# A change to a kernel

A Trainium2 kernel in Tile. Each change is traced through the code before it is run; then its result is given, and at the end why.

## The inputs

From the reference program:

~~~python
D_MODEL = 1024
BATCH = 1
SEQ = 512
DEPTH = 2
HEAD_DIM = 64
N_SLOTS = D_MODEL // HEAD_DIM
SB_HEADS = N_SLOTS // 2
SB_WIDTH = SB_HEADS * HEAD_DIM
DIFF_HEADS = N_SLOTS // 4
DIFF_VDIM = 2 * HEAD_DIM
DIFF_WIDTH = DIFF_HEADS * DIFF_VDIM
DIFF_QK_WIDTH = DIFF_HEADS * 2 * HEAD_DIM
EVEN_IN = 3 * SB_WIDTH + 2 * DIFF_QK_WIDTH + DIFF_WIDTH
DIL_HEADS = N_SLOTS
ODD_IN = 3 * DIL_HEADS * HEAD_DIM
DIL_BRANCHES = ((128, 1), (512, 4), (2048, 16))
W_MAX = 2048
Q_BLOCK = 128
NUM_BUCKETS = 32
MAX_DISTANCE = 128
D_FF = 4 * D_MODEL
PLE_DIM = 256
N_EVEN = (DEPTH + 1) // 2
N_ODD = DEPTH // 2
NORM_EPS = 1e-6
SUBLN_EPS = 1e-5
NEG = -1e30
kernel_name = "hybrid_stickbreak_diff_dilated_trunk"
_drawn_inputs = setup_inputs
def setup_inputs(seed: int = 0) -> dict:
    key = jax.random.key(seed)
    ks = jax.random.split(key, 24)
    nrm = jax.random.normal
    f32 = jnp.float32
    D = D_MODEL
    return {
        "x": nrm(ks[0], (BATCH, SEQ, D), f32),
        "p": nrm(ks[1], (DEPTH, BATCH, SEQ, PLE_DIM), f32),
        "t5_table": 0.5 * nrm(ks[2], (NUM_BUCKETS, N_SLOTS), f32),
        "w_in_even": nrm(ks[3], (N_EVEN, D, EVEN_IN), f32) * D ** -0.5,
        "w_out_even": nrm(ks[4], (N_EVEN, SB_WIDTH + DIFF_WIDTH, D), f32) * (SB_WIDTH + DIFF_WIDTH) ** -0.5,
        "lambda_q1": 0.1 * nrm(ks[5], (N_EVEN, HEAD_DIM), f32),
        "lambda_k1": 0.1 * nrm(ks[6], (N_EVEN, HEAD_DIM), f32),
        "lambda_q2": 0.1 * nrm(ks[7], (N_EVEN, HEAD_DIM), f32),
        "lambda_k2": 0.1 * nrm(ks[8], (N_EVEN, HEAD_DIM), f32),
        "subln_g": 1.0 + 0.02 * nrm(ks[9], (N_EVEN, DIFF_VDIM), f32),
        "w_in_odd": nrm(ks[10], (N_ODD, D, ODD_IN), f32) * D ** -0.5,
        "w_out_odd": nrm(ks[11], (N_ODD, DIL_HEADS * HEAD_DIM, D), f32) * (DIL_HEADS * HEAD_DIM) ** -0.5,
        "norm_mix_g": 1.0 + 0.02 * nrm(ks[12], (DEPTH, D), f32),
        "norm_mlp_g": 1.0 + 0.02 * nrm(ks[13], (DEPTH, D), f32),
        "w_mlp_up": nrm(ks[14], (DEPTH, D, D_FF), f32) * D ** -0.5,
        "w_mlp_down": nrm(ks[15], (DEPTH, D_FF, D), f32) * D_FF ** -0.5,
        "norm_ple_g": 1.0 + 0.02 * nrm(ks[16], (DEPTH, D), f32),
        "w_ple_gate": nrm(ks[17], (DEPTH, D, D), f32) * D ** -0.5,
        "w_ple_proj": nrm(ks[18], (DEPTH, PLE_DIM, D), f32) * PLE_DIM ** -0.5,
        "final_norm_g": 1.0 + 0.02 * nrm(ks[19], (D,), f32),
    }
def setup_inputs(seed=0):
    import zlib
    import numpy as np
    out = dict(_drawn_inputs(seed))
    spreads = {}
    factors = {'lambda_q1': 8.0,
     'lambda_k2': 2.956,
     'subln_g': 5.209,
     'norm_mix_g': 2.82,
     'norm_mlp_g': 2.744,
     'norm_ple_g': 8.0,
     'final_norm_g': 2.841}
    for name, (base, spread) in spreads.items():
        noise = np.random.default_rng([zlib.crc32(name.encode()), seed]).standard_normal(out[name].shape)
        drawn = base * np.exp(spread * noise) if base else spread * noise
        out[name] = __import__('jax').numpy.asarray(drawn.astype(out[name].dtype))
    for name, factor in factors.items():
        out[name] = (out[name] * factor).astype(out[name].dtype)
    return out
~~~

## The kernel

This version passes the check below.

~~~python
import math
from contextlib import ExitStack
import numpy as np
import concourse.bass as bass
import concourse.tile as tile
from concourse import mybir
from concourse.masks import make_identity
from concourse._compat import with_exitstack
F32 = mybir.dt.float32
F32R = mybir.dt.float32r
I32 = mybir.dt.int32
AF = mybir.ActivationFunctionType
ALU = mybir.AluOpType
AX = mybir.AxisListType
P = 128
D = 1024
S = 512
KT = D // P
QT = S // P
HD = 64
FF = 4 * D
PLE = 256
DEPTH = 2
NORM_EPS = 1e-6
SUBLN_EPS = 1e-5
LAMBDA_INIT = 0.8 - 0.6 * math.exp(-0.3 * 0)
BIG = 1e30
UL = 640
WARM = 16
PVLAG = 1
GROUPS = ((2, 3, 0, 1), (0, 1, 2, 3))
def _bucket(dist):
    n = np.maximum(dist, 0)
    nf = np.maximum(n, 1).astype(np.float32)
    large = 16 + (np.log(nf / np.float32(16)) / np.float32(math.log(8.0)) * np.float32(16)).astype(np.int32)
    return np.where(n < 16, n, np.minimum(large, 31))
def _consts():
    d = np.arange(UL) - P
    onehot = np.zeros((32, UL), np.float32)
    b = _bucket(d)
    onehot[b, np.arange(UL)] = 1.0
    offs = np.zeros((2, UL), np.float32)
    cnt = (
        ((d >= 0) & (d <= 128)).astype(np.int64)
        + ((d >= 0) & (d <= 512) & (d % 4 == 0))
        + ((d >= 0) & (d <= 2048) & (d % 16 == 0))
    )
    offs[0] = np.where(d >= 0, 0.0, BIG)
    offs[1] = np.where(cnt > 0, -np.log(np.maximum(cnt, 1)), BIG)
    return onehot, offs
@with_exitstack
def trunk(
    ctx: ExitStack,
    tc: tile.TileContext,
    xT, pT, gvec, t5_table, lambdas, w_in, w_outa, w_outb, w_up, w_down, w_gate, w_proj,
    final_norm_g, onehot, offs, out,
):
    nc = tc.nc
    uid = [0]
    def nm(s):
        uid[0] += 1
        return f"{s}_{uid[0]}"
    cpool = ctx.enter_context(tc.tile_pool(name="cpool", bufs=1))
    dpool = ctx.enter_context(tc.tile_pool(name="dpool", bufs=1, space=bass.MemoryType.DRAM))
    wpool = ctx.enter_context(tc.tile_pool(name="wpool", bufs=2))
    apool = ctx.enter_context(tc.tile_pool(name="apool", bufs=8))
    spool = ctx.enter_context(tc.tile_pool(name="spool", bufs=8))
    psum = ctx.enter_context(tc.tile_pool(name="psum", bufs=2, space=bass.MemoryType.PSUM))
    def const(shape, name, dtype=F32):
        return cpool.tile(shape, dtype, tag=name, name=name)
    T_BUFS = {"e": 4, "tmp": 1}
    def t2k(tag, pool=None):
        return (pool or spool).tile([P, S], F32, tag=tag, name=nm(tag), bufs=T_BUFS.get(tag, 2))
    def col(name="c"):
        return spool.tile([P, 1], F32, tag="col", name=nm(name), bufs=24)
    PS_BUFS = {"mm": 4, "sc": 2, "tp": 1, "pv": 1}
    def ps(tag):
        return psum.tile([P, S], F32, tag=tag, name=nm(tag), bufs=PS_BUFS[tag])
    wide = ["mm", "mm", "mm", "mm", "sc", "sc", "tp", "pv"]
    wide_i = [0]
    def ps_wide():
        t = ps(wide[wide_i[0] % 8])
        wide_i[0] += 1
        return t
    lo_eng = [nc.gpsimd]
    def wload(src):
        raw = wpool.tile([P, src.shape[-1]], F32, tag="raw", name=nm("raw"), bufs=2)
        nc.sync.dma_start(raw, src)
        return raw
    def wsplit(raw, i, nk, n, pool=None):
        bufs = 3 if pool is None else 4
        hi = (pool or wpool).tile([P, nk, n], F32R, tag="wh", name=nm("wh"), bufs=bufs)
        lo = (pool or wpool).tile([P, nk, n], F32R, tag="wl", name=nm("wl"), bufs=bufs)
        src = raw[:, i * nk * n:(i + 1) * nk * n].rearrange("p (k c) -> p k c", k=nk)
        nc.scalar.activation(hi, src, AF.Copy)
        lo_eng[0].tensor_tensor(lo, src, hi.bitcast(F32), op=ALU.subtract)
        return hi, lo
    def block(src, nk, n):
        raw = wload(src)
        return [wsplit(raw, i, nk, n) for i in range(src.shape[-1] // (nk * n))]
    def mm3(acc, lh, ll, rh, rl, start, stop):
        nc.tensor.matmul(acc, lh, rh, start=start, stop=False)
        nc.tensor.matmul(acc, lh, rl, start=False, stop=False)
        nc.tensor.matmul(acc, ll, rh, start=False, stop=stop)
    def lin(acc, wh, wl, ahl, k0, nk, start=True, stop=True):
        for k in range(nk):
            ah, al = ahl[k0 + k]
            mm3(acc, wh[:, k], wl[:, k], ah, al, start and k == 0, stop and k == nk - 1)
    def lin_units(accs, ws, ahl, k0, nk, outer):
        pairs = [(i, k) for k in range(nk) for i in range(len(accs))] if outer else \
            [(i, k) for i in range(len(accs)) for k in range(nk)]
        for i, k in pairs:
            ah, al = ahl[k0 + k]
            mm3(accs[i], ws[i][0][:, k], ws[i][1][:, k], ah, al, k == 0, k == nk - 1)
            yield 2.0
    def run(units):
        for _ in units:
            pass
    def interleave(units, total, steps):
        spent, at = 0.0, 0
        for cost in units:
            spent += cost
            while at < len(steps) and at * total < spent * len(steps):
                steps[at]()
                at += 1
        for step in steps[at:]:
            step()
    def split_tile(src, scale=None, bufs=8):
        hi = apool.tile([P, S], F32R, tag="hi", name=nm("hi"), bufs=bufs)
        lo = apool.tile([P, S], F32R, tag="lo", name=nm("lo"), bufs=bufs)
        if scale is None:
            nc.scalar.activation(hi, src, AF.Copy)
            nc.vector.tensor_tensor(lo, src, hi.bitcast(F32), op=ALU.subtract)
        else:
            nc.scalar.activation(hi, src, AF.Copy, scale=scale)
            nc.vector.scalar_tensor_tensor(lo, src, scale, hi.bitcast(F32), op0=ALU.mult, op1=ALU.subtract)
        return hi, lo
    ident = const([P, P], "ident")
    make_identity(nc, ident)
    ones_d = const([P, P], "ones_d")
    nc.vector.memset(ones_d, 1.0 / D)
    eps_n = const([P, 1], "eps_n")
    nc.vector.memset(eps_n, NORM_EPS)
    eps_s = const([P, 1], "eps_s")
    nc.vector.memset(eps_s, SUBLN_EPS)
    sbmask = const([P, P], "sbmask")
    nc.gpsimd.memset(sbmask, 0.0)
    nc.gpsimd.affine_select(
        out=sbmask, in_=sbmask, compare_op=ALU.is_gt, fill=-BIG, base=0,
        pattern=[[-1, P]], channel_multiplier=1,
    )
    def rsqrt(y, t, mean, eps, eps_t, scale=1.0, tables=None):
        ln = nc.scalar.activation(y, mean, AF.Ln, bias=eps_t, scale=scale)
        if tables is not None:
            order(ln.ins, tables)
        nc.scalar.activation(y, y, AF.Exp, scale=-0.5)
        nc.vector.tensor_tensor(t, y, y, op=ALU.mult)
        nc.vector.scalar_tensor_tensor(t, mean, eps / scale, t, op0=ALU.add, op1=ALU.mult)
        nc.vector.scalar_tensor_tensor(y, t, 3.0 / scale, y, op0=ALU.subtract, op1=ALU.mult)
    def use_tables(after):
        ins = nc.scalar.preload_act_table_set("natural_log_exp_and_others").ins
        for a in after:
            order(ins, a)
        return ins
    def order(later, earlier):
        tc.add_manual_dep(
            later, earlier.name,
            mybir.DependencyInfo(mybir.DependencyClass.NoSync, mybir.DependencyReason.DATA),
            reason="activation tables")
    class Norm:
        def __init__(self, kind, layer):
            self.kind, self.layer, self.hl, self.acc = kind, layer, {}, None
        def done(self, k, stats=True):
            self.hl[k] = split_tile(h[k], gcol(self.kind, self.layer, k))
            if stats:
                self.stats(k)
        def stats(self, k):
            if self.acc is None:
                self.acc = t2k("rstd")
                nc.scalar.activation(self.acc, h[k], AF.Square)
            else:
                sq = t2k("e")
                nc.scalar.activation(sq, h[k], AF.Square)
                nc.vector.tensor_tensor(self.acc, self.acc, sq, op=ALU.add)
        def finish(self, tables=None):
            mp = ps("tp")
            nc.tensor.matmul(mp, ones_d, self.acc, start=True, stop=True)
            rsqrt(self.acc, t2k("e"), mp, NORM_EPS, eps_n, tables=tables)
            return self.acc
        def parts(self):
            return [self.hl[k] for k in range(KT)]
    def newton(y, x, t):
        nc.vector.tensor_tensor(t, y, y, op=ALU.mult)
        nc.vector.scalar_tensor_tensor(t, t, -0.5, x, op0=ALU.mult, op1=ALU.mult)
        nc.vector.scalar_tensor_tensor(y, t, 1.5, y, op0=ALU.add, op1=ALU.mult)
    def rsqrt_cols(dst, x, t):
        nc.vector.tensor_scalar(dst.bitcast(I32), x.bitcast(I32), 1, None, op0=ALU.arith_shift_right)
        nc.vector.tensor_scalar(
            dst.bitcast(I32), dst.bitcast(I32), -1, 0x5F3759DF, op0=ALU.mult, op1=ALU.add)
        for _ in range(3):
            newton(dst, x, t)
    def tok_cols(rstd):
        rp = ps("tp")
        for t in range(QT):
            nc.tensor.transpose(rp[:, t * P:(t + 1) * P], rstd[:, t * P:(t + 1) * P], ident)
        rc = spool.tile([P, QT], F32, tag="rcol", name=nm("rcol"), bufs=2)
        nc.vector.tensor_scalar(rc, rp.rearrange("p (t c) -> p t c", c=P)[:, :, 0], -0.5, None, op0=ALU.mult)
        return rc
    h = [const([P, S], f"h{k}") for k in range(KT)]
    gcols = const([P, 49], "gcols")
    gsub = const([P, 1], "gsub")
    neglam = const([P, 1], "neglam")
    def gcol(kind, layer, k):
        j = 16 * kind + 8 * layer + k
        return gcols[:, j:j + 1]
    nc.scalar.preload_act_table_set("natural_log_exp_and_others")
    warm = ps("mm")
    for _ in range(WARM):
        nc.tensor.matmul(warm[:, 0:P], ident, ident, start=True, stop=True)
    norm = Norm(0, 0)
    raw0 = wpool.tile([P, 2 * KT * P], F32, tag="raw", name=nm("raw"), bufs=2)
    nc.sync.dma_start(gcols, gvec)
    for k in range(KT):
        nc.sync.dma_start(h[k], xT[k])
        if k in (0, 3):
            half = slice(0, KT * P) if k == 0 else slice(KT * P, 2 * KT * P)
            nc.sync.dma_start(raw0[:, half], w_in[0, 0, :, half])
    blk0 = []
    for k in range(KT):
        norm.done(k, stats=False)
        if k in (0, 3):
            lo_eng[0] = nc.vector
            blk0.append(wsplit(raw0, len(blk0), KT, P))
            lo_eng[0] = nc.gpsimd
    for k in range(KT):
        norm.stats(k)
    urow = dpool.tile([2, 16, UL], F32, tag="urow", name="urow")
    def prepare():
        a, b, c, d = (t2k("e") for _ in range(4))
        lamt = t2k("tmp")[:, 0:4 * HD].rearrange("p (j c) -> p j c", j=4)
        nc.sync.dma_start(d[0:32, 384:400], t5_table)
        nc.sync.dma_start(a[0:32], onehot[:, 0:512])
        nc.sync.dma_start(d[0:32, 0:128], onehot[:, 512:640])
        for l, m in enumerate((b, c)):
            nc.sync.dma_start(m[0:16], bass.AP(tensor=offs.tensor, offset=offs.offset + l * UL, ap=[[0, 16], [1, 512]]))
        nc.sync.dma_start(
            d[0:16, 128:384].rearrange("p (l c) -> p l c", l=2),
            bass.AP(tensor=offs.tensor, offset=offs.offset + 512, ap=[[0, 16], [UL, 2], [1, 128]]))
        nc.sync.dma_start(lamt, bass.AP(tensor=lambdas.tensor, offset=lambdas.offset, ap=[[0, P], [HD, 4], [1, HD]]))
        for c0, src, offm in ((0, a[0:32], (b[0:16], c[0:16])),
                              (512, d[0:32, 0:128], (d[0:16, 128:256], d[0:16, 256:384]))):
            up = ps("sc")[0:16, 0:src.shape[-1]]
            nc.tensor.matmul(up, d[0:32, 384:400], src, start=True, stop=True)
            for l in range(2):
                nc.vector.scalar_tensor_tensor(offm[l], up, -1.0, offm[l], op0=ALU.mult, op1=ALU.add)
                nc.sync.dma_start(urow[l, :, c0:c0 + src.shape[-1]], offm[l])
        nc.vector.tensor_tensor(lamt[:, 0:2, :], lamt[:, 0:2, :], lamt[:, 2:4, :], op=ALU.mult)
        lsum = const([P, 2], "lsum")
        nc.vector.reduce_sum(lsum, lamt[:, 0:2, :], axis=AX.X)
        nc.scalar.activation(lsum, lsum, AF.Exp)
        nc.vector.tensor_tensor(neglam, lsum[:, 1:2], lsum[:, 0:1], op=ALU.subtract)
        nc.vector.tensor_scalar(neglam, neglam, -LAMBDA_INIT, None, op0=ALU.add)
        nc.vector.tensor_scalar(gsub, gcols[:, 48:49], -0.5 * (D // P) * (1.0 - LAMBDA_INIT), None, op0=ALU.mult)
    def mixer(layer, norm, nxt):
        st = ExitStack()
        mpool = st.enter_context(tc.tile_pool(name=f"mpool{layer}", bufs=2))
        NSLOT = 13
        pth = [mpool.tile([P, NSLOT, P], F32R, tag=f"pth{i}", name=nm("pth"), bufs=1) for i in range(2)]
        ptl = [mpool.tile([P, NSLOT, P], F32R, tag=f"ptl{i}", name=nm("ptl"), bufs=1) for i in range(2)]
        for t in pth + ptl:
            nc.gpsimd.memset(t[:, 11, :].bitcast(F32), 0.0)
        pt_i = [0]
        ahl = norm.parts()
        stat = {}
        def statistics():
            stat["rstd"] = norm.finish(use_tables(sig_tail) if layer else None)
            stat["rcol"] = tok_cols(stat["rstd"])
        nblk = [0]
        def next_block():
            nblk[0] += 1
            return w_in[layer, nblk[0] - 1]
        first = []
        oT = [mpool.tile([P, S], F32, tag=f"o{k}", name=nm("o"), bufs=1) for k in range(KT)]
        def project(g, cur):
            kind = "dil" if layer else ("sb" if g < 2 else "diff")
            start = not first
            first.append(g)
            v = mpool.tile([P, QT, 512], F32R, tag="v", name=nm("v"), bufs=2)
            def values():
                raw = wload(next_block())
                accs = [ps_wide() if start else ps("mm") for _ in range(QT)]
                for half in range(2):
                    wh, wl = wsplit(raw, half, 4, 256)
                    for t in range(QT):
                        for k in range(4):
                            ah, al = ahl[4 * half + k]
                            tk = slice(t * P, (t + 1) * P)
                            mm3(accs[t][:, 0:256], ah[:, tk], al[:, tk], wh[:, k], wl[:, k],
                                half == 0 and k == 0, half == 1 and k == 3)
                            yield 1.0
                        if half == 1:
                            evacuate_values(t, accs[t])
            def evacuate_values(t, acc):
                sc = stat["rcol"][:, t:t + 1]
                if kind == "diff":
                    src = acc[:, 0:256]
                    vh, vl = v[:, t, 0:256], v[:, t, 256:512]
                else:
                    src = acc[:, 0:256].rearrange("p (a c) -> p a c", a=4)
                    vv = v[:, t, :].rearrange("p (a b c) -> p a b c", a=4, b=2)
                    vh, vl = vv[:, :, 0, :], vv[:, :, 1, :]
                nc.scalar.activation(vh, src, AF.Copy, scale=sc)
                nc.vector.scalar_tensor_tensor(vl, src, sc, vh.bitcast(F32), op0=ALU.mult, op1=ALU.subtract)
            heads = []
            def queries_keys():
                qscale = -0.5 * HD ** -0.5 if kind == "sb" else 0.5 * HD ** -0.5
                qk = []
                for isq in (True, False):
                    src = next_block()
                    blk = blk0 if isq and start and not layer else block(src, KT, P)
                    accs = [ps_wide() if start else ps("mm") for _ in range(2)]
                    if start:
                        yield from lin_units(accs, blk, ahl, 0, KT, True)
                        if isq:
                            statistics()
                        for i, acc in enumerate(accs):
                            evacuate(isq, i, acc, qk, qscale)
                    else:
                        for i, acc in enumerate(accs):
                            yield from lin_units([acc], [blk[i]], ahl, 0, KT, False)
                            evacuate(isq, i, acc, qk, qscale)
            def evacuate(isq, i, acc, qk, qscale):
                rstd = stat["rstd"]
                f = t2k("tmp")
                if isq:
                    nc.vector.scalar_tensor_tensor(f, acc, qscale, rstd, op0=ALU.mult, op1=ALU.mult)
                    q1 = [mpool.tile([P, S], F32R, tag="q1", name=nm("q1"), bufs=6) for _ in range(2)]
                    q2 = [mpool.tile([P, S], F32R, tag="q2", name=nm("q2"), bufs=6) for _ in range(2)]
                    for s in range(2):
                        a = slice(64 * s, 64 * s + 64)
                        b = slice(64 - 64 * s, 128 - 64 * s)
                        nc.scalar.activation(q1[s][a], f[a], AF.Copy)
                        nc.scalar.activation(q1[s][b], f[a], AF.Copy)
                        nc.vector.tensor_tensor(q2[s][a], f[a], q1[s][a].bitcast(F32), op=ALU.subtract)
                        nc.vector.tensor_tensor(q2[s][b], f[a], q1[s][a].bitcast(F32), op=ALU.subtract)
                    qk.append((q1, q2))
                else:
                    nc.vector.scalar_tensor_tensor(f, acc, -0.5, rstd, op0=ALU.mult, op1=ALU.mult)
                    kk = [mpool.tile([P, S], F32R, tag="kk", name=nm("kk"), bufs=6) for _ in range(2)]
                    for s in range(2):
                        a = slice(64 * s, 64 * s + 64)
                        b = slice(64 - 64 * s, 128 - 64 * s)
                        nc.scalar.activation(kk[s][a], f[a], AF.Copy)
                        nc.vector.tensor_tensor(kk[s][b], f[a], kk[s][a].bitcast(F32), op=ALU.subtract)
                    for s in range(2):
                        heads.append((qk[i][0][s], qk[i][1][s], kk[s]))
            cur.extend((g, kind, v, heads))
            if start:
                wide_i[0] = 0
                yield from queries_keys()
                yield from values()
            else:
                yield from values()
                yield from queries_keys()
        def scores(hd, i):
            q1, q2, kk = hd
            n = max(256, P * (i + 1))
            sp = ps("sc")
            qs = slice(i * P, (i + 1) * P)
            nc.tensor.matmul(sp[:, 0:n], q1[:, qs], kk[:, 0:n], start=True, stop=False)
            nc.tensor.matmul(sp[:, 0:n], q2[:, qs], kk[:, 0:n], start=False, stop=True)
            return sp
        def load_bias(slot):
            bt = mpool.tile([P, S], F32, tag="bias", name=nm("bias"), bufs=2)
            src = bass.AP(tensor=urow.tensor, offset=urow.offset + (layer * 16 + slot) * UL + 1, ap=[[1, P], [1, S]])
            nc.sync.dma_start(bt, src)
            return bt
        def soft(hd, bt, i):
            n = P * (i + 1)
            sp = scores(hd, i)
            e = t2k("e")
            mn, s, r = col("mn"), col("s"), col("r")
            nc.vector.tensor_tensor_reduce(
                e[:, 0:n], sp[:, 0:n], bt[:, 0:n][:, ::-1], op0=ALU.add, op1=ALU.min,
                scale=1.0, scalar=3e38, accum_out=mn)
            nc.scalar.activation(e[:, 0:n], e[:, 0:n], AF.Exp, scale=-1.0, bias=mn, accum_out=s)
            nc.vector.reciprocal(r, s)
            return e, r
        def transpose_in(e, i, pt):
            n = P * (i + 1)
            tp = ps("tp")
            for j in range(i + 1):
                nc.tensor.transpose(tp[:, j * P:(j + 1) * P], e[:, j * P:(j + 1) * P], ident)
            src = tp[:, 0:n].rearrange("p (j c) -> p j c", c=P)
            dh = pth[pt][:, i:i + 3 * i + 1:3, :]
            dl = ptl[pt][:, i:i + 3 * i + 1:3, :]
            nc.scalar.activation(dh, src, AF.Copy)
            nc.vector.tensor_tensor(dl, src, dh.bitcast(F32), op=ALU.subtract)
        def pv(parts):
            op = ps("pv")
            nmm = len(parts) * QT
            c = 0
            for j in range(QT):
                s0, q0 = (11, 256) if j == 3 else (4 * j, P * j)
                for stat, pt in parts:
                    mov = pt[:, s0:3 * j + 4, :].rearrange("p a b -> p (a b)")
                    nc.tensor.matmul(op[:, q0:S], stat(j), mov, start=c == 0, stop=c == nmm - 1)
                    c += 1
            return op
        def attend(g, kind, v, heads):
            LAG = 2
            nh = 2 if kind == "diff" else 4
            pts = [(pt_i[0] + x) % 2 for x in range(nh)]
            pt_i[0] += nh
            bias, ready = {}, {}
            def weights(x, i):
                n = P * (i + 1)
                if kind == "diff":
                    if i == 0:
                        slot = 8 + 2 * (2 * (g - 2) + x)
                        bias[x] = [load_bias(slot + m) for m in range(2)]
                    e0, r0 = soft(heads[2 * x], bias[x][0], i)
                    e1, r1 = soft(heads[2 * x + 1], bias[x][1], i)
                    nc.vector.tensor_scalar(e1[:, 0:n], e1[:, 0:n], r1, neglam, op0=ALU.mult, op1=ALU.mult)
                    nc.vector.scalar_tensor_tensor(
                        e0[:, 0:n], e0[:, 0:n], r0, e1[:, 0:n], op0=ALU.mult, op1=ALU.add)
                    return e0
                if kind == "dil":
                    if i == 0:
                        bias[x] = load_bias(4 * g + x)
                    e, r = soft(heads[x], bias[x], i)
                    nc.vector.tensor_scalar(e[:, 0:n], e[:, 0:n], r, None, op0=ALU.mult)
                    return e
                sp = scores(heads[x], i)
                dg = slice(i * P, (i + 1) * P)
                nc.vector.tensor_tensor(sp[:, dg], sp[:, dg], sbmask, op=ALU.add)
                e = t2k("e")
                kp = t2k("e")
                nc.scalar.activation(e[:, 0:n], sp[:, 0:n], AF.Sigmoid)
                sg = nc.scalar.activation(kp[:, 0:n], sp[:, 0:n], AF.Sigmoid, scale=-1.0)
                sig_tail[:] = [sg.ins]
                kr = kp[:, 0:n][:, ::-1]
                nc.vector.tensor_tensor_scan(kr, kr, kr, 1.0, op0=ALU.mult, op1=ALU.bypass)
                nc.vector.tensor_tensor(e[:, 0:n - 1], e[:, 0:n - 1], kp[:, 1:n], op=ALU.mult)
                return e
            def combine(x):
                hi, lo = pth[pts[x]], ptl[pts[x]]
                if kind == "diff":
                    vh = lambda j: v[:, j, P * x:P * x + P]
                    vl = lambda j: v[:, j, 256 + P * x:256 + P * x + P]
                    op = pv([(vh, hi), (vh, lo), (vl, hi)])
                    o = oT[2 * g + x]
                    nc.scalar.activation(o, op, AF.Copy)
                    return
                vs = lambda j: v[:, j, P * x:P * x + P]
                op = pv([(vs, hi), (vs, lo)])
                a = slice(64 * (x % 2), 64 * (x % 2) + 64)
                b = slice(64 - 64 * (x % 2), 128 - 64 * (x % 2))
                o = oT[2 * g + x // 2]
                nc.scalar.activation(o[a], op[b], AF.Copy)
                nc.vector.tensor_tensor(o[a], op[a], o[a], op=ALU.add)
            def subnorm(x):
                o = oT[2 * g + x]
                sq, rs = t2k("tmp2"), t2k("tmp2")
                nc.scalar.activation(sq, o, AF.Square)
                mp = ps("pv")
                nc.tensor.matmul(mp, ones_d, sq, start=True, stop=True)
                rsqrt(rs, sq, mp, SUBLN_EPS, eps_s, scale=float(D // P))
                nc.vector.scalar_tensor_tensor(o, o, gsub, rs, op0=ALU.mult, op1=ALU.mult)
            def step(n):
                if n < QT * nh:
                    ready[n] = weights(n // QT, n % QT)
                m = n - LAG
                if 0 <= m < QT * nh:
                    transpose_in(ready.pop(m), m % QT, pts[m // QT])
                m = n - LAG - PVLAG
                if m >= 0 and m % QT == QT - 1 and m // QT < nh:
                    combine(m // QT)
                    if kind == "diff":
                        subnorm(m // QT)
            return [(lambda n=n: step(n)) for n in range(QT * nh + LAG + PVLAG)]
        groups = GROUPS[layer]
        tiles = [2 * g + d for g in groups for d in range(2)]
        ohl = []
        def out_first():
            ohl.extend(split_tile(oT[k]) for k in tiles[0:6])
            for c in range(4):
                for i, ws in enumerate(block(w_outa[layer, c], 6, P)):
                    acc = ps("mm")
                    yield from lin_units([acc], [ws], ohl, 0, 6, False)
                    nc.vector.tensor_tensor(h[2 * c + i], h[2 * c + i], acc, op=ALU.add)
        cur = []
        run(project(groups[0], cur))
        if layer == 0:
            prepare()
        for g in groups[1:]:
            steps = attend(*cur)
            cur = []
            interleave(project(g, cur), 96.0, steps)
        interleave(out_first(), 96.0, attend(*cur))
        ohl += [split_tile(oT[k]) for k in tiles[6:8]]
        for c, (wh, wl) in enumerate(block(w_outb[layer], 2, 512)):
            for i in range(4):
                acc = ps_wide()
                cs = slice(i * P, (i + 1) * P)
                lin(acc, wh[:, :, cs], wl[:, :, cs], ohl, 6, 2)
                nc.vector.tensor_tensor(h[4 * c + i], h[4 * c + i], acc, op=ALU.add)
                nxt.done(4 * c + i)
        st.close()
    def mlp(layer, fpool, norm, nxt):
        ahl = norm.parts()
        rstd = None
        NCH = 4
        for ch in range(NCH):
            uhl = []
            for c in range(4):
                blk = block(w_up[layer, 4 * ch + c], KT, P)
                accs = [ps_wide() for _ in range(2)]
                run(lin_units(accs, blk, ahl, 0, KT, ch == 0 and c == 0))
                if rstd is None:
                    rstd = norm.finish(use_tables(sig_tail) if layer == 0 else None)
                for acc in accs:
                    u = t2k("u", fpool)
                    nc.vector.scalar_tensor_tensor(u, acc, 0.0, rstd, op0=ALU.max, op1=ALU.mult)
                    nc.scalar.activation(u, u, AF.Square, scale=0.5)
                    uh = fpool.tile([P, S], F32R, tag="uh", name=nm("uh"), bufs=12)
                    ul = fpool.tile([P, S], F32R, tag="ul", name=nm("ul"), bufs=12)
                    nc.scalar.activation(uh, u, AF.Copy)
                    nc.vector.tensor_tensor(ul, u, uh.bitcast(F32), op=ALU.subtract)
                    uhl.append((uh, ul))
            for c in range(4):
                blk = block(w_down[layer, 4 * ch + c], KT, P)
                for i in range(2):
                    acc = ps_wide()
                    lin(acc, blk[i][0], blk[i][1], uhl, 0, KT)
                    nc.vector.tensor_tensor(h[2 * c + i], h[2 * c + i], acc, op=ALU.add)
                    if ch == NCH - 1:
                        nxt.done(2 * c + i)
    def ple_input(layer, fpool):
        phl = []
        for k in range(2):
            pf = fpool.tile([P, S], F32, tag=f"pf{k}", name=nm("pf"), bufs=1)
            nc.sync.dma_start(pf, pT[layer, k])
            hi = fpool.tile([P, S], F32R, tag=f"ph{k}", name=nm("ph"), bufs=1)
            lo = fpool.tile([P, S], F32R, tag=f"pl{k}", name=nm("pl"), bufs=1)
            nc.scalar.activation(hi, pf, AF.Copy)
            nc.vector.tensor_tensor(lo, pf, hi.bitcast(F32), op=ALU.subtract)
            phl.append((hi, lo))
        return phl
    def ple_proj(layer, fpool):
        phl = ple_input(layer, fpool)
        pj = []
        for c, (wh, wl) in enumerate(block(w_proj[layer], 2, 512)):
            for i in range(4):
                acc = ps_wide()
                sl = slice(i * P, (i + 1) * P)
                for k in range(2):
                    if layer < DEPTH - 1:
                        mm3(acc, wh[:, k, sl], wl[:, k, sl], phl[k][0], phl[k][1], k == 0, k == 1)
                    else:
                        mm3(acc, phl[k][0][:, sl], phl[k][1][:, sl], wh[:, k], wl[:, k], k == 0, k == 1)
                t = fpool.tile([P, S], F32, tag=f"pj{4 * c + i}", name=nm("pj"), bufs=1)
                nc.scalar.activation(t, acc, AF.Copy)
                pj.append(t)
        return pj
    def ple_t(layer, fpool, pj, norm, nxt):
        ahl = norm.parts()
        for c in range(4):
            blk = block(w_gate[layer, c], KT, P)
            accs = [ps_wide() for _ in range(2)]
            run(lin_units(accs, blk, ahl, 0, KT, c == 0))
            if c == 0:
                rstd = norm.finish()
            for i, acc in enumerate(accs):
                k = 2 * c + i
                gt = t2k("gt", fpool)
                nc.vector.tensor_tensor(gt, acc, rstd, op=ALU.mult)
                sg = nc.scalar.activation(gt, gt, AF.Sigmoid, scale=-0.5)
                sig_tail[:] = [sg.ins]
                nc.vector.tensor_tensor(gt, gt, pj[k], op=ALU.mult)
                nc.vector.tensor_tensor(h[k], h[k], gt, op=ALU.add)
                nxt.done(k)
    def ple_final(layer, fpool, pj, norm):
        gb = fpool.tile([P, D], F32, tag="gb", name=nm("gb"), bufs=1)
        nc.sync.dma_start(gb, bass.AP(tensor=final_norm_g.tensor, offset=final_norm_g.offset, ap=[[0, P], [1, D]]))
        ahl = norm.parts()
        hk = []
        for t in range(QT):
            ht = fpool.tile([P, D], F32, tag=f"ht{t}", name=nm("ht"), bufs=1)
            for c in range(2):
                tp = ps("tp")
                for k in range(4):
                    nc.tensor.transpose(tp[:, k * P:(k + 1) * P], h[4 * c + k][:, t * P:(t + 1) * P], ident)
                nc.vector.tensor_copy(ht[:, 512 * c:512 * c + 512], tp)
            hk.append(ht)
        ssq = [fpool.tile([P, 3], F32, tag=f"ssq{t}", name=nm("ssq"), bufs=1) for t in range(QT)]
        done = []
        def finish(t, r, after=None):
            cp = nc.scalar.activation(hk[t][:, 0:512], hk[t][:, 0:512], AF.Copy, scale=r)
            nc.sync.dma_start(out[0, t * P:(t + 1) * P, 0:512], hk[t][:, 0:512])
            sc = nc.vector.scalar_tensor_tensor(
                hk[t][:, 512:1024], hk[t][:, 512:1024], r, gb[:, 512:1024], op0=ALU.mult, op1=ALU.mult)
            if after:
                order(cp.ins, after[0].ins)
                order(sc.ins, after[1].ins)
            nc.sync.dma_start(out[0, t * P:(t + 1) * P, 512:1024], hk[t][:, 512:1024])
        for c in range(2):
            gw = []
            for half in range(2):
                raw = wload(w_gate[layer, 2 * c + half])
                for b in range(2):
                    gw.append(wsplit(raw, b, 2, 512, pool=fpool))
            parts = [[(0, 512)]] * QT if c == 0 else [[(0, 512)]] * (QT - 1) + [[(0, 256), (256, 256)]]
            accs = [[ps_wide() for _ in pt] for pt in parts]
            def contract(t, b, i):
                tk = slice(t * P, (t + 1) * P)
                c0, n = parts[t][i]
                wh, wl = gw[b]
                for k in range(2):
                    ah, al = ahl[2 * b + k]
                    mm3(accs[t][i][:, 0:n], ah[:, tk], al[:, tk], wh[:, k, c0:c0 + n], wl[:, k, c0:c0 + n],
                        b == 0 and k == 0, b == 3 and k == 1)
            if c == 0:
                for b in range(4):
                    for t in range(QT):
                        contract(t, b, 0)
                    if b == 1:
                        rcol = tok_cols(norm.finish())
            for t in range(QT):
                last = c == 1 and t == QT - 1
                for i, (c0, n) in enumerate(parts[t]):
                    if c == 1:
                        for b in range(4):
                            contract(t, b, i)
                    gt = t2k("gt", fpool)[:, 0:n]
                    hs = hk[t][:, 512 * c + c0:512 * c + c0 + n]
                    sg = nc.scalar.activation(gt, accs[t][i][:, 0:n], AF.Sigmoid, scale=rcol[:, t:t + 1])
                    nc.vector.tensor_tensor(gt, gt, pj[4 * c + t][:, c0:c0 + n], op=ALU.mult)
                    ad = nc.vector.tensor_tensor(hs, hs, gt, op=ALU.add)
                    nc.scalar.activation(gt, hs, AF.Square, accum_out=ssq[t][:, c + i:c + i + 1])
                if c == 0:
                    nc.gpsimd.tensor_tensor(hk[t][:, 0:512], hk[t][:, 0:512], gb[:, 0:512], op=ALU.mult)
                    continue
                m, r, w = (spool.tile([P, 1], F32, tag="fin", name=nm("fin"), bufs=6) for _ in range(3))
                sq = ssq[t]
                nc.vector.tensor_tensor(m, sq[:, 0:1], sq[:, 1:2], op=ALU.add)
                nc.vector.tensor_scalar(m, m, 1.0 / D, NORM_EPS, op0=ALU.mult, op1=ALU.add)
                if last:
                    tables = use_tables([sg.ins])
                    ln = nc.scalar.activation(r, sq[:, 2:3], AF.Ln, scale=1.0 / D, bias=m)
                    order(ln.ins, tables)
                    nc.scalar.activation(r, r, AF.Exp, scale=-0.5)
                    nc.vector.scalar_tensor_tensor(m, sq[:, 2:3], 1.0 / D, m, op0=ALU.mult, op1=ALU.add)
                    newton(r, m, w)
                else:
                    rsqrt_cols(r, m, w)
                done.append((t, r))
                if t < QT - 2:
                    finish(*done.pop())
        for t, r in done[::-1]:
            finish(t, r, None if t == QT - 1 else (sg, ad))
    sig_tail = []
    for layer in range(DEPTH):
        n_mlp, n_ple, n_next = Norm(1, layer), Norm(2, layer), Norm(0, layer + 1)
        mixer(layer, norm, n_mlp)
        with tc.tile_pool(name=f"ppool{layer}", bufs=1) as ppool:
            lo_eng[0] = nc.vector
            pj = ple_proj(layer, ppool)
            with tc.tile_pool(name=f"fpool{layer}", bufs=1) as fpool:
                mlp(layer, fpool, n_mlp, n_ple)
            with tc.tile_pool(name=f"gpool{layer}", bufs=1) as gpool:
                if layer < DEPTH - 1:
                    ple_t(layer, gpool, pj, n_ple, n_next)
                else:
                    ple_final(layer, gpool, pj, n_ple)
        norm = n_next
        lo_eng[0] = nc.gpsimd
def _pack(w, rows, c0, n, subs, split_rows=False):
    t = np.stack([w[r * P:(r + 1) * P, c0:c0 + n] for r in rows], axis=1)
    if split_rows:
        t = t.reshape(P, subs, len(rows) // subs, n)
    else:
        t = t.reshape(P, len(rows), subs, n // subs).transpose(0, 2, 1, 3)
    return t.reshape(P, -1)
def _feeds(a):
    tiles = [[2 * g + d for g in gs for d in range(2)] for gs in GROUPS]
    all8 = range(KT)
    w_in = []
    for layer, w in enumerate((a["w_in_even"][0], a["w_in_odd"][0])):
        blocks = []
        for j, g in enumerate(GROUPS[layer]):
            if layer:
                q, k, v = 256 * g, D + 256 * g, 2 * D + 256 * g
            elif g < 2:
                q, k, v = 256 * g, 512 + 256 * g, 1024 + 256 * g
            else:
                q, k, v = 1536 + 256 * (g - 2), 2048 + 256 * (g - 2), 2560 + 256 * (g - 2)
            qk = [_pack(w, all8, c, 256, 2) for c in (q, k)]
            vv = [_pack(w, all8, v, 256, 2, True)]
            blocks += vv + qk if j else qk + vv
        w_in.append(blocks)
    w_out = (a["w_out_even"][0], a["w_out_odd"][0])
    up, down, gate, proj = (a[n] for n in ("w_mlp_up", "w_mlp_down", "w_ple_gate", "w_ple_proj"))
    layers = range(DEPTH)
    gs = [a[n].reshape(DEPTH * KT, P) for n in ("norm_mix_g", "norm_mlp_g", "norm_ple_g")] + [a["subln_g"]]
    onehot, offs = _consts()
    feeds = {
        "xT": a["x"][0].T.reshape(KT, P, S),
        "pT": a["p"][:, 0].transpose(0, 2, 1).reshape(DEPTH, 2, P, S),
        "gvec": np.concatenate(gs, axis=0).T,
        "t5_table": a["t5_table"],
        "lambdas": np.concatenate([a[n] for n in ("lambda_q1", "lambda_q2", "lambda_k1", "lambda_k2")], axis=0),
        "w_in": np.array(w_in),
        "w_outa": np.array([[_pack(w_out[l], tiles[l][:6], 256 * c, 256, 2) for c in range(4)] for l in layers]),
        "w_outb": np.array([_pack(w_out[l], tiles[l][6:], 0, D, 2) for l in layers]),
        "w_up": np.array([[_pack(up[l], all8, 256 * c, 256, 2) for c in range(16)] for l in layers]),
        "w_down": np.array([[_pack(down[l], range(8 * ch, 8 * ch + 8), 256 * c, 256, 2)
                             for ch in range(4) for c in range(4)] for l in layers]),
        "w_gate": np.array([[_pack(gate[0], all8, 256 * c, 256, 2) for c in range(4)],
                            [_pack(gate[1], range(4 * hf, 4 * hf + 4), 512 * c, 512, 2, True)
                             for c in range(2) for hf in range(2)]]),
        "w_proj": np.array([_pack(proj[l], range(2), 0, D, 2) for l in layers]),
        "final_norm_g": a["final_norm_g"],
        "onehot": onehot,
        "offs": offs,
    }
    return {n: np.ascontiguousarray(v) for n, v in feeds.items()}
_OUTS = [((1, S, D), "float32")]
def kernel(**inputs):
    import concourse.bacc as _bacc
    import concourse.tile as _tile
    from concourse.bass_utils import run_bass_kernel_spmd as _run
    nc = _bacc.Bacc("TRN2", target_bir_lowering=False, num_devices=1)
    arrays, args = {}, []
    for name, a in _feeds({n: np.asarray(v) for n, v in inputs.items()}).items():
        arrays[f"in_{name}_dram"] = a
        args.append(nc.dram_tensor(f"in_{name}_dram", a.shape, mybir.dt.from_np(a.dtype), kind="ExternalInput").ap())
    for i, (shape, dtype) in enumerate(_OUTS):
        dt = mybir.dt.from_np(np.dtype(dtype))
        args.append(nc.dram_tensor(f"out_{i}_dram", shape, dt, kind="ExternalOutput").ap())
    with _tile.TileContext(nc) as tc:
        trunk(tc, *args)
    r = _run(nc, [arrays], core_ids=[0])
    return r.results[0]["out_0_dram"]
~~~

## The check

Each version is built for the chip and then run in the instruction-level simulator with its race detector on. The run must end, and the outputs must be finite and agree with the reference within bounds. A version can fail by a data race, a semaphore race, a deadlock, NaN or inf, wrong values, a read of memory that it has not written, or a refusal by the build. The simulator fills memory that was never written with NaN and refuses most reads of bytes that still belong to an earlier tile. Tile gives a tile its slot at its first write; tiles of one tag take their slots in the order in which the code first writes them, while other ready work may be reordered; a deadlock over slots is found when the kernel is built.

## Change 1, to the kernel above

~~~diff
--- before.py
+++ after.py
@@ -69,8 +69,8 @@
     def const(shape, name, dtype=F32):
         return cpool.tile(shape, dtype, tag=name, name=name)
     T_BUFS = {"e": 4, "tmp": 1}
-    def t2k(tag, pool=None):
-        return (pool or spool).tile([P, S], F32, tag=tag, name=nm(tag), bufs=T_BUFS.get(tag, 2))
+    def t2k(tag, pool=None, dtype=F32):
+        return (pool or spool).tile([P, S], dtype, tag=tag, name=nm(tag), bufs=T_BUFS.get(tag, 2))
     def col(name="c"):
         return spool.tile([P, 1], F32, tag="col", name=nm(name), bufs=24)
     PS_BUFS = {"mm": 4, "sc": 2, "tp": 1, "pv": 1}
@@ -139,6 +139,8 @@
     make_identity(nc, ident)
     ones_d = const([P, P], "ones_d")
     nc.vector.memset(ones_d, 1.0 / D)
+    ones_r = const([P, P], "ones_r", F32R)
+    nc.vector.tensor_copy(ones_r, ones_d)
     eps_n = const([P, 1], "eps_n")
     nc.vector.memset(eps_n, NORM_EPS)
     eps_s = const([P, 1], "eps_s")
@@ -184,7 +186,11 @@
                 nc.vector.tensor_tensor(self.acc, self.acc, sq, op=ALU.add)
         def finish(self, tables=None):
             mp = ps("tp")
-            nc.tensor.matmul(mp, ones_d, self.acc, start=True, stop=True)
+            hi, lo = t2k("e", dtype=F32R), t2k("e", dtype=F32R)
+            nc.scalar.activation(hi, self.acc, AF.Copy)
+            nc.vector.tensor_tensor(lo, self.acc, hi.bitcast(F32), op=ALU.subtract)
+            nc.tensor.matmul(mp, ones_r, hi, start=True, stop=False)
+            nc.tensor.matmul(mp, ones_r, lo, start=False, stop=True)
             rsqrt(self.acc, t2k("e"), mp, NORM_EPS, eps_n, tables=tables)
             return self.acc
         def parts(self):
@@ -222,13 +228,13 @@
     nc.sync.dma_start(gcols, gvec)
     for k in range(KT):
         nc.sync.dma_start(h[k], xT[k])
-        if k in (0, 3):
+        if k in (0, 1):
             half = slice(0, KT * P) if k == 0 else slice(KT * P, 2 * KT * P)
             nc.sync.dma_start(raw0[:, half], w_in[0, 0, :, half])
     blk0 = []
     for k in range(KT):
         norm.done(k, stats=False)
-        if k in (0, 3):
+        if k in (0, 1):
             lo_eng[0] = nc.vector
             blk0.append(wsplit(raw0, len(blk0), KT, P))
             lo_eng[0] = nc.gpsimd
@@ -476,9 +482,10 @@
                 m = n - LAG - PVLAG
                 if m >= 0 and m % QT == QT - 1 and m // QT < nh:
                     combine(m // QT)
-                    if kind == "diff":
-                        subnorm(m // QT)
-            return [(lambda n=n: step(n)) for n in range(QT * nh + LAG + PVLAG)]
+                m -= 1
+                if kind == "diff" and m >= 0 and m % QT == QT - 1 and m // QT < nh:
+                    subnorm(m // QT)
+            return [(lambda n=n: step(n)) for n in range(QT * nh + LAG + PVLAG + (kind == "diff"))]
         groups = GROUPS[layer]
         tiles = [2 * g + d for g in groups for d in range(2)]
         ohl = []
@@ -497,7 +504,7 @@
             steps = attend(*cur)
             cur = []
             interleave(project(g, cur), 96.0, steps)
-        interleave(out_first(), 96.0, attend(*cur))
+        interleave(out_first(), 60.0, attend(*cur))
         ohl += [split_tile(oT[k]) for k in tiles[6:8]]
         for c, (wh, wl) in enumerate(block(w_outb[layer], 2, 512)):
             for i in range(4):
@@ -595,14 +602,14 @@
             hk.append(ht)
         ssq = [fpool.tile([P, 3], F32, tag=f"ssq{t}", name=nm("ssq"), bufs=1) for t in range(QT)]
         done = []
-        def finish(t, r, after=None):
+        def finish(t, r, after=()):
             cp = nc.scalar.activation(hk[t][:, 0:512], hk[t][:, 0:512], AF.Copy, scale=r)
             nc.sync.dma_start(out[0, t * P:(t + 1) * P, 0:512], hk[t][:, 0:512])
             sc = nc.vector.scalar_tensor_tensor(
                 hk[t][:, 512:1024], hk[t][:, 512:1024], r, gb[:, 512:1024], op0=ALU.mult, op1=ALU.mult)
-            if after:
-                order(cp.ins, after[0].ins)
-                order(sc.ins, after[1].ins)
+            for a in after:
+                order(cp.ins, a.ins)
+            return cp, sc
             nc.sync.dma_start(out[0, t * P:(t + 1) * P, 512:1024], hk[t][:, 512:1024])
         for c in range(2):
             gw = []
@@ -649,7 +656,7 @@
                     tables = use_tables([sg.ins])
                     ln = nc.scalar.activation(r, sq[:, 2:3], AF.Ln, scale=1.0 / D, bias=m)
                     order(ln.ins, tables)
-                    nc.scalar.activation(r, r, AF.Exp, scale=-0.5)
+                    ex = nc.scalar.activation(r, r, AF.Exp, scale=-0.5)
                     nc.vector.scalar_tensor_tensor(m, sq[:, 2:3], 1.0 / D, m, op0=ALU.mult, op1=ALU.add)
                     newton(r, m, w)
                 else:
@@ -658,7 +665,7 @@
                 if t < QT - 2:
                     finish(*done.pop())
         for t, r in done[::-1]:
-            finish(t, r, None if t == QT - 1 else (sg, ad))
+            finish(t, r, () if t == QT - 1 else (ex,))
     sig_tail = []
     for layer in range(DEPTH):
         n_mlp, n_ple, n_next = Norm(1, layer), Norm(2, layer), Norm(0, layer + 1)
~~~

### Trace

1. The hunks, in the diff's order.
   - `t2k` gains `dtype`; same `[P, S]` shape and tags.
   - `ones_r`: new `[P, P]` F32R constant in `cpool`, 512 B per partition, copied from `ones_d`.
   - `Norm.finish`: `hi`, `lo` in tag "e" (4 slots), two F32R matmuls into one "tp" bank.
   - First loads: the second half of `raw0` is loaded after `h[1]`, not `h[3]`; its `wsplit` moves likewise.
   - `step`: `subnorm` runs one step later; diff groups get one more step.
   - `interleave(out_first(), 60.0, ...)` instead of 96.0.
   - `ple_final.finish`: `after` becomes a tuple, the vector ordering goes, `return cp, sc` is put in.
   - `ex` names the last `Exp`; the last loop passes `(ex,)`.

2. `ones_r`: is it written before it is read, and legal? `nc.vector.tensor_copy(ones_r, ones_d)` follows the memset of `ones_d`. Both are SBUF with equal shapes. The value 1/1024 is a power of two, so rounding to F32R loses nothing. The first reader is in `finish`, much later in the program, and Tile tracks that read.

3. Space in the mixer, bytes per partition, slots padded to 32.
   - `cpool`: h 16384, four 512 B tiles 2048, gcols 224, five small ones 160; 18816.
   - `wpool`: raw 2 x 8192, wh 3 x 4096, wl 3 x 4096; 40960.
   - `apool`: 16 x 2048 = 32768.
   - `spool`: e 8192, tmp 2048, tmp2 4096, rstd 4096, col 768, rcol 64, fin 192; 19456.
   - `mpool`: pth and ptl 4 x 6656 = 26624, o 16384, v 16384, q1/q2/kk 18 x 2048 = 36864, bias 4096; 100352.
   - The sum is 212352. The Trainium skill's SBUF page gives 224 KiB less 16 KiB of descriptor scratch, about 208 KiB = 212992. That leaves a few hundred bytes. It is tight, but it fits on these figures. The later phases replace `mpool` by smaller pools.

4. `Norm.finish` and slots of "e". The order of first writes is `hi`, `lo`, then `t2k("e")` as `t` inside `rsqrt`. Does any of the three need a slot still held by something that waits on it? Earlier "e" tiles are the `sq` squares, freed by the add into `self.acc`. In layers run inside `run(project(...))` no attention step is in flight. Four slots hold three live tiles, so no cycle forms.

5. Numbers and flags. `hi` is `acc` rounded, and `lo` is `acc - hi.bitcast(F32)`, as in `split_tile`. The matmuls have `start=True, stop=False` then `start=False, stop=True`, both over 512 columns and 128 partitions of one bank. The second accumulates on bits that the first set. The product is `ones_r.T @ (hi + lo)`, within a small rounding of the former fp32 result. `rsqrt` overwrites `self.acc` only after the matmul result, and its readers are tracked.

6. First loads. `raw0[:, half]` for k = 1 covers columns 1024 to 2047. `wsplit(raw0, 1, KT, P)` reads exactly columns 1024 to 2047. `len(blk0)` is 0 at k = 0 and 1 at k = 1, so the halves match. Only DMA order differs. Closed by the tracked dependency on `raw0`.

7. `step` for diff, nh = 2: 4*2 + 2 + 1 + 1 = 12 steps.
   - n = 6: m = 3, `combine(0)`.
   - n = 7: m = 4, no combine; then m = 3, `subnorm(0)`.
   - n = 10: m = 7, `combine(1)`.
   - n = 11: m = 8, 8 % 4 = 0, no combine; then m = 7, 7 // 4 = 1 < 2, `subnorm(1)`.
   
   At n = 11 `transpose_in` sees m = 9, refused by `m < QT * nh`. Each `subnorm(x)` runs once, after `combine(x)`. The "pv" bank alternates `combine`, `subnorm`, each evacuated before the next first write. For other kinds `(kind == "diff")` adds 0.

8. Does any reader take `oT` before the late `subnorm`? `GROUPS[0]` is (2, 3, 0, 1), so the diff groups finish during the projections of 3 and 0. `out_first` splits `oT` only after that. Its six tiles are those of the first three groups.

9. Total 60.0: `out_first` yields 4 x 2 x 6 units of 2.0 = 96. Steps are used up at 60, and `steps[at:]` is empty at the end. With 16 + 3 = 19 steps, at spent = 2.0 only step 0 runs. `while at < len(steps)` guards the excess. `out_first` uses "mm", attention uses "sc", "tp", "pv"; no bank tag is shared.

10. `ple_final.finish`, as Python runs it: `cp` is issued, then the DMA of columns 0:512, then `sc` on columns 512:1024, then the loop over `after`, then `return cp, sc`. The next line, `nc.sync.dma_start(out[0, t * P:(t + 1) * P, 512:1024], hk[t][:, 512:1024])`, stands after the return at the same indentation. Is it reached on any path? The return is outside the `for a in after` loop and unconditional, so never.

11. Calls: t = 0 and 1 through `finish(*done.pop())`, then t = 3 and t = 2 in the last loop. All four skip the second store. Does another line write `out` there? The only other mention is the store of `0:512`. So `out[0, 0:512, 512:1024]` gets no write: half of the output, 512 x 512 floats, on every schedule.

12. What appears there? `out_0_dram` is an ExternalOutput, and nothing gives it contents. Memory that was never written holds NaN in the simulator, so the finiteness check meets NaN in that half. No instruction in the kernel reads these bytes, so a refused read during the run does not arise.

13. Remaining: `ex` is bound in the `last` branch at t = 3, before the final loop. `order(cp.ins, ex.ins)` makes the copy for t = 2 follow an earlier ScalarE instruction; no cycle. The "fin" tag has 6 slots, with t = 2 and t = 3 holding three each.

14. Weighing: the missing store is certain on every schedule. The margin of a few hundred bytes is the only thing that could stop the kernel earlier, and it closes on the figures of step 3. The build and the run are expected to finish, with columns 512 to 1023 of the output left as NaN. Were the output buffer zeroed instead, the same fault would show as wrong values.

Verdict before the run: it produces NaN or inf (chance of passing: 2 in 100).

### Result

The version produced NaN or inf.

~~~text
output 0 (1, 512, 1024): relative error nan (under 2e-2 is asked for); farthest at (0, 0, 512): nan for -1.2759382724761963; 262144 of 524288 elements are not finite
~~~

## Trying a fix

Steps 10 and 11 found this fault. The message's 262144 non-finite elements are their 512 x 512 unstored floats, and (0, 0, 512) is the first of them. The added `return cp, sc` set it off; the repair must let the store run before returning.

~~~diff
--- before.py
+++ after.py
@@ -610,6 +610,6 @@
             for a in after:
                 order(cp.ins, a.ins)
+            nc.sync.dma_start(out[0, t * P:(t + 1) * P, 512:1024], hk[t][:, 512:1024])
             return cp, sc
-            nc.sync.dma_start(out[0, t * P:(t + 1) * P, 512:1024], hk[t][:, 512:1024])
         for c in range(2):
             gw = []
~~~

All four calls of `finish` now store both halves, so every one of the 524288 output elements is written. The store reads what `sc` wrote, a dependency that Tile tracks. No tile is added, so the space total stands. The remaining risk is a wrong value that the NaN hid, in either half; the F32R split in `Norm.finish` and the later `subnorm` keep the arithmetic close to the former, so that risk is small. Chance of passing: 96 in 100.

The patched version passed the check.

The run confirms that the patch cures the fault: both halves are stored, and the finite values agree with the reference. It gives up nothing of the change and adds no ordering; the return stays, after the store. No other printed place needs the same mend. The F32R matmuls, the later `subnorm` and the 60.0 total passed together, and none is proven by a run of its own; the patched version was not run on a chip.

## Why change 1 failed

The deciding rule, that memory never written holds NaN, comes from the stated check; the missing instruction comes from the code. Before the change, `finish` ended with the store of columns 512 to 1023 and had no `return`, so each call emitted both stores. A chip would be harmed too, since half of the output would keep whatever its buffer held; this was not run.

The trace in hindsight. The forecast was right, and steps 10 to 12 reached the real cause.

Two side statements are false. Step 6 says "Only DMA order differs": the second `wsplit` also moves, now issued right after `norm.done(1, stats=False)`, as step 1 had noted. Step 9 says "Steps are used up at 60": the last of 19 steps needs 18 x 60 = 1080 < 19 x spent, which 56 misses (1064) and 58 meets (1102), so they are used up at 58.

The space sum of step 3 recounts to 212352, leaving a few hundred bytes. The runs settle that the build accepted it, in the failing version and in the patched version alike.

To carry over. When a change adds a `return` to a helper that also issues instructions, check which instructions after it are no longer reached, and confirm that every slice of the output still has a store that is reached.
